# A change to a kernel

A Trainium2 kernel in raw Bass. Each change is traced through the code before it is run; then its result is given, and at the end why.

## The inputs

From the reference program:

~~~python
D_MODEL = 2048
BATCH = 1
SEQ = 256
DEPTH = 1
MEM_LEN = 256
N_BRANCH = 4
MIX_WIDTH = D_MODEL // 4
NSA_HEAD_DIM = 64
NSA_HEADS = MIX_WIDTH // NSA_HEAD_DIM
NSA_KV_GROUPS = 2
NSA_GQA = NSA_HEADS // NSA_KV_GROUPS
NSA_N_BRANCH = 3
NSA_CMP_LEN = 32
NSA_CMP_STRIDE = 16
NSA_SEL_BLOCK = 64
NSA_N_SEL = 16
NSA_WINDOW = 512
NSA_Q_BLOCK = 128
NSA_FORCE_SCORE = 1e6
HGRN_HEAD_DIM = 128
HGRN_HEADS = MIX_WIDTH // HGRN_HEAD_DIM
HGRN_CHUNK = 64
HGRN_F_MIN = 1e-6
POOL_WINDOWS = (2, 4, 8, 16)
POOL_GROUPS = 4
POOL_GROUP_DIM = MIX_WIDTH // POOL_GROUPS
SG_CHUNK = 128
SG_HEADS = 4
SG_HEAD_DIM = MIX_WIDTH // SG_HEADS
X_HEADS = 4
X_HEAD_DIM = 128
X_WIDTH = X_HEADS * X_HEAD_DIM
D_FF = 5632
CONV_WIDTH = 3
LN_EPS = 1e-5
NEG_INF = -1e30
DEEPNORM_ALPHA = (2 * DEPTH) ** 0.25
DEEPNORM_BETA = (8 * DEPTH) ** -0.25
W_IN_COLS = sum(IN_SPLITS)
N_MEM = 256
MLSTM_WIDTH = D_MODEL // 2
MLSTM_HEADS = 4
MLSTM_HEAD_DIM = MLSTM_WIDTH // MLSTM_HEADS
MLSTM_CHUNK = 64
def setup_inputs(seed=0):
    out = dict(first_inputs(seed))
    for name, value in second_inputs(seed + 1).items():
        if name != "x":
            out[name + "_2"] = value
    return out
def setup_inputs(seed=0):
    import zlib
    import numpy as np
    out = dict(_drawn_inputs(seed))
    spreads = {}
    factors = {'nsa_cmp_pos': 2.89,
     'hgrn_norm_g': 6.471,
     'pool_scale': 4.862,
     'sg_ln_g': 8.0,
     'sg_ln_b': 8.0,
     'sg_b': 5.568,
     'mem_ln_g': 8.0,
     'mem_ln_b': 7.231,
     'ffn_conv_b': 8.0,
     'conv_b_2': 8.0,
     'mh_g_2': 8.0,
     'rel_bias_2': 3.138}
    for name, (base, spread) in spreads.items():
        noise = np.random.default_rng([zlib.crc32(name.encode()), seed]).standard_normal(out[name].shape)
        drawn = base * np.exp(spread * noise) if base else spread * noise
        out[name] = jnp.asarray(drawn.astype(out[name].dtype))
    for name, factor in factors.items():
        out[name] = (out[name] * factor).astype(out[name].dtype)
    return out
~~~

## The kernel

This version passes the check below. Parts that the changes do not touch are left out, as marked.

~~~python
from contextlib import ExitStack, contextmanager
import numpy as np
import concourse.bass as bass
from concourse import mybir
F32 = mybir.dt.float32
F32R = mybir.dt.float32r
ALU = mybir.AluOpType
ACT = mybir.ActivationFunctionType
AX = mybir.AxisListType.X
P = 128
T = 256
NT = T // P
D = 2048
DC = D // P
CB = 4
UNIT = CB * P
SLOTS = 4
NB = D // UNIT
# ... lines 19 to 21 left out
ALPHA = 2.0 ** 0.25
EPS = 1e-5
NEG = -1e30
FAR = 1e35
MIX = 512
C_Q, C_KV, C_HG, C_POOL, C_SG, C_MERGE = 0, 512, 1304, 3352, 3864, 4888
C2_GATE, C2_DQ = 4096, 4104
# ... lines 29 to 34 stand in the diff
          ("ffn2_in", 8 * FB), ("ffn2_out", 4 * FB)]
BASE, _n = {}, 0
for _name, _u in STAGES:
    BASE[_name] = _n
    _n += _u
UNITS = _n
FIRST_GATE = 12
# ... lines 42 to 58 left out
def shape_tables():
# ... lines 60 to 70 left out
    nsa = np.concatenate([alibi] + cmp_d, 1)
# ... lines 72 to 84 left out
    lg = 16 + (np.log(big / 16) / np.float32(np.log(2048 / 16)) * 16).astype(np.int32)
    bucket = np.where(d < 16, d, np.minimum(lg, REL - 1))
    hot = np.zeros((P, SKEW))
    hot[:REL] = (np.arange(REL)[:, None] == bucket[None, :])
    parts = {"core": core, "nsa": nsa, "level": level, "cnt": cnt, "dil": dil, "causal": causal, "hot": hot}
    at, n = {}, 0
    for k, v in parts.items():
# ... lines 92 to 97 stand in the diff
    def at(self, key, k=1):
        self.n[key] = self.n.get(key, 0) + k
        return self.n[key] + self.off.get(key, 0)
    def now(self, key):
        return self.n.get(key, 0) + self.off.get(key, 0)
    @contextmanager
    def loop(self, i, first, times, per):
# ... lines 105 to 107 left out
        for k in set(self.n) | set(per):
            assert self.n.get(k, 0) - begin.get(k, 0) == per.get(k, 0), (k, self.n.get(k, 0) - begin.get(k, 0))
            self.n[k] = begin.get(k, 0) + per.get(k, 0) * times
        self.off = {}
class Shadow:
    def __init__(self, first, end, blocks):
        self.first, self.end, self.blocks = BASE[first], BASE[end], blocks
        assert self.end - self.first == CB * len(blocks)
    def upto(self, unit, k):
        assert k <= SLOTS
# ... lines 118 to 120 left out
def two_blocks(nc, a, tables, out):
    tab_at, _ = shape_tables()
    ctx = ExitStack()
    with ctx:
        def place(name, at, shape, dt=F32):
            n = int(np.prod(shape[1:])) * 4
            assert at + n <= 229344, (name, at + n)
            return nc.alloc_sbuf_tensor_at(name, shape, dt, offset=at)
        def sem(name):
            return ctx.enter_context(nc.semaphore(name))
        KB = 1024
        W0 = 16512
        wraw = place("wraw", W0, [P, SLOTS, CB, UNIT])
        whi = place("whi", W0 + 32 * KB, [P, SLOTS, CB, UNIT], F32R)
        wlo = place("wlo", W0 + 64 * KB, [P, SLOTS, CB, UNIT], F32R)
# ... lines 136 to 149 left out
        Y1 = Y0 + 2 * KB + 5 * P * 4
# ... lines 151 to 175 left out
        m_v = place("m_v", Y1 + 14 * KB, [P, NT, MIX])
# ... lines 177 to 181 left out
        g_v = place("g_v", X0 + 8 * KB, [P, NT, MIX])
        g_g = place("g_g", X0 + 12 * KB, [P, NT, MIX])
        g_p = place("g_p", Y1 + 16 * KB, [P, 4 * T])
        g_mask = place("g_mask", Y1 + 20 * KB, [P, 7, P])
        g_norm = place("g_norm", Y1 + 24 * KB, [P, MIX])
        g_qh = place("g_qh", Y1, [P, 4 * T])
        g_kh = place("g_kh", Y1 + 4 * KB, [P, 4 * T])
        g_a = place("g_a", Y1 + 8 * KB, [P, 4, NT, P])
        g_t = place("g_t", Y1 + 12 * KB, [P, 4 * T])
        p_c = place("p_c", Z0, [P, 4, T])
        p_inv = place("p_inv", Y1, [P, 4, T])
        p_w = place("p_w", Y1 + 4 * KB, [P, 4, P])
        p_a = place("p_a", Y1 + 6 * KB, [P, 4, T])
# ... lines 195 to 205 stand in the diff
        x_k = place("x_k", Y1 + 4 * KB, [P, 4, T])
        x_v = place("x_v", Y1 + 8 * KB, [P, NT, MIX])
        x_s = place("x_s", Y1 + 12 * KB, [P, 4, T])
        x_pt = place("x_pt", Y1 + 16 * KB, [P, NT, 4 * P])
        x_v2 = place("x_v2", Y1 + 20 * KB, [P, NT, MIX])
        d_in = [[place(f"d{x}{g}", at + 4 * j * KB, [P, 4, T] if x != "v" else [P, NT, MIX]) for j, x in enumerate("qkv")]
                for g, at in ((0, X0), (1, Z0))]
# ... lines 213 to 220 left out
        l_in = [[place(f"l{x}{g}", at + 4 * j * KB, [P, 4, T] if x in "qk" else [P, NT, MIX]) for j, x in enumerate("qkvo")]
                for g, at in ((0, X0), (1, Z0))]
        l_norm = place("l_norm", Y1 + 16 * KB, [P, MIX])
# ... lines 224 to 234 left out
        l_h = place("l_h", Y1 + 10 * KB, [P, MIX])
# ... lines 236 to 243 left out
        gate_dram = nc.dram_tensor("gate_dram", [4, NB, P, 4 * T], F32)
        bias_dram = nc.dram_tensor("bias_dram", [8, P, SKEW], F32)
        loaded = [sem(f"loaded{j}") for j in range(SLOTS)]
# ... lines 247 to 249 left out
        block_saved = sem("block_saved")
# ... lines 251 to 255 left out
        operand = sem("operand")
        params_in = sem("params_in")
        params_turned = sem("params_turned")
        small_in = sem("small_in")
# ... lines 260 to 263 left out
        piece_ready = sem("piece_ready")
# ... lines 265 to 270 left out
        gate_done = sem("gate_done")
        gate_spilled = sem("gate_spilled")
        gate_loaded = [sem(f"gate_loaded{j}") for j in range(2)]
        conv_done = sem("conv_done")
        silu_done = sem("silu_done")
        silu_used = sem("silu_used")
        merge_added = sem("merge_added")
        hidden_ready = sem("hidden_ready")
        bias_out = sem("bias_out")
        answer_ready = sem("answer_ready")
# ... lines 281 to 287 stand in the diff
            return 4 * WHOLE.index(name) + n
        def col(name, c=0, n=1):
            t, r = ROW_AT[name]
            return pcol[:, t, r + c:r + c + n]
        def wide(ap, n):
            return ap.unsqueeze(2).to_broadcast([ap.shape[0], ap.shape[1], n])
# ... lines 294 to 308 left out
                     "cb2": a["conv_b_2"][0]}
        prow_src |= {f"cw{j}": a["ffn_conv_w"][0, j] for j in range(3)} | {f"c2w{j}": a["conv_w_2"][0, j] for j in range(4)}
        behind_sparse = Shadow("hgrn", "merge", [("F", g_q), ("F", g_k), ("T", g_v), ("T", g_g), ("F", p_c),
                                                 ("T", s_u), ("T", s_v)] + [("F", None)] * (4 * NB))
        behind_lstm = Shadow("mlstm1", "out2", [*zip("FFTT", l_in[1]), *zip("FFT", d_in[0]), *zip("FFT", d_in[1])])
        block = ctx.enter_context(nc.Block())
        @block.sync
# ... lines 316 to 321 stand in the diff
                    sp.wait_ge(lo_done, g - SLOTS)
                if perm:
                    for j in range(4):
                        for h in range(2):
                            sp.dma_start(wraw[:, slot, :, j * P + h * 64:j * P + h * 64 + 64],
                                         src[:, :, h * 256 + j * 64:h * 256 + j * 64 + 64]).then_inc(loaded[slot], 16)
                else:
                    sp.dma_start(wraw[:, slot, :, 0:cols], src).then_inc(loaded[slot], 16)
            def column(mat, c0, cols=UNIT, k=D, r0=0):
                for u in range(k // UNIT):
                    load(rows(mat, r0 + u * UNIT, c0, cols), cols)
            sp.dma_start(tok[:, :, :], a["x"][0].rearrange("(n p) d -> p n d", p=P)).then_inc(tokens_in, 16)
            sp.wait_ge(params_in, 16 * (len(ROWS) + 1))
# ... lines 335 to 340 stand in the diff
            column(a["xattn_v"][0], 0)
            for j in range(4):
                column(win, C_HG + j * MIX)
            column(win, C_POOL)
            column(win, C_SG)
            column(win, C_SG + MIX)
# ... lines 347 to 355 stand in the diff
                        for u in range(4):
                            load(mat[u * UNIT:(u + 1) * UNIT, bass.ds(i * 2 * UNIT + cb * UNIT, UNIT)]
                                 .rearrange("(k p) n -> p k n", p=P))
            def ffn(gate, gate_c, up, up_c, down):
                with sp.Fori(0, FB) as i, w.loop(i, 0, FB, {"unit": 8}):
                    for mat, c0 in ((gate, gate_c), (up, up_c)):
                        for u in range(4):
                            load(mat[u * UNIT:(u + 1) * UNIT, bass.ds(i * UNIT + c0, UNIT)]
                                 .rearrange("(k p) n -> p k n", p=P))
                with sp.Fori(0, FB) as i, w.loop(i, 0, FB, {"unit": 4}):
                    for cb in range(NB):
                        load(down[bass.ds(i * UNIT, UNIT), cb * UNIT:(cb + 1) * UNIT]
                             .rearrange("(k p) n -> p k n", p=P))
            square(a["w_mix_out"][0])
# ... lines 370 to 376 stand in the diff
                    column(win2, c0 + g * UNIT)
# ... lines 378 to 383 stand in the diff
                        load(rows(a["w_out_2"][0], u * UNIT, cb * UNIT))
            column(a["w_out_2"][0], 2 * UNIT)
            sp.wait_ge(piece_ready, pieces("mixed2"))
            sp.dma_start(mtok2[:, :, :], a["mem_2"][0].rearrange("(n p) d -> p n d", p=P)).then_inc(tokens_in, 16)
            column(a["w_out_2"][0], 3 * UNIT)
            column(a["xk_2"][0], 0)
            column(a["xv_2"][0], 0)
            column(a["xq_2"][0], 0)
            with sp.Fori(1, 4) as i, w.loop(i, 1, 3, {"unit": 12}):
# ... lines 393 to 397 left out
            ffn(a["w1_2"][0], 0, a["w3_2"][0], 0, a["w2_2"][0])
            assert w.n["unit"] == UNITS
            for q in range(4):
                c = slice(q * UNIT, (q + 1) * UNIT)
                sp.wait_ge(answer_ready, q + 1)
                sp.dma_start(out[0].rearrange("(n p) d -> p n d", p=P)[:, :, c], outt[:, :, c]).then_inc(out_done, 16)
# ... lines 404 to 410 stand in the diff
                                       ALU.subtract).then_inc(lo_done, 1)
        @block.scalar
        def _(act):
            w = Walk()
            def hi(n, first_load=16):
                for _ in range(n):
                    g = w.at("unit")
                    slot = (w.n["unit"] - 1) % SLOTS
                    act.wait_ge(loaded[slot], w.at(f"slot{slot}", first_load))
                    if w.n["unit"] > SLOTS:
                        act.wait_ge(unit_done, g - SLOTS)
# ... lines 422 to 436 left out
            def norm(ahead=0, units=4, more=None, late=0):
                for cb in range(4):
                    hi(more[cb] if more else ahead if cb == 3 else units)
# ... lines 440 to 442 left out
            at_unit = [behind_sparse.first]
            gates = [0]
            def fill(shadow, k):
                hi(min(at_unit[0] + SLOTS, shadow.end) - w.n["unit"])
                while shadow is behind_sparse and gates[0] < (at_unit[0] - BASE["gates"]) // CB:
                    save_gates()
                at_unit[0] = shadow.upto(at_unit[0], k)
            def save_gates():
                n = gates[0]
                if n:
                    act.wait_ge(gate_spilled, 16 * n)
                act.wait_ge(unit_done, BASE["gates"] + CB * (n + 1))
                act.activation(g_out[:, :], pair(FIRST_GATE + n), ACT.Sigmoid).then_inc(gate_done, 1)
                act.wait_ge(gate_done, n + 1)
                act.dma_start(gate_dram[n // NB, n % NB], g_out[:, :]).then_inc(gate_spilled, 16)
                gates[0] += 1
# ... lines 459 to 466 left out
            act.wait_ge(operand, after("bias"))
# ... lines 468 to 476 left out
            act.wait_ge(piece_ready, pieces("memory"))
            small(n_tab[:, :], tab("nsa"))
# ... lines 479 to 485 left out
            for j, x in enumerate((m_k, m_v)):
                act.wait_ge(block_saved, 4 + j)
                act.dma_start(kv_dram[j], x[:, :, :].rearrange("p a b -> p (a b)")).then_inc(kv_out, 16)
            fill(behind_sparse, 2)
            for g in range(2):
                for qt in range(NT):
                    for br in range(3):
                        n = NCMP if br == 0 else P * (qt + 1)
                        fill(behind_sparse, 3)
                        mapping((n_s[:, :, 0:n], n_s[:, :, 0:n], ACT.Exp))
# ... lines 496 to 501 stand in the diff
            mapping((st[:, 0:4], st[:, 0:4], ACT.Exp))
            fill(behind_sparse, 4)
            mapping((g_k[:, :, :], g_k[:, :, :], ACT.Sigmoid))
            mapping((g_p[:, :], g_k[:, :, :].rearrange("p h t -> p (h t)"), ACT.Ln))
            for l in range(8):
                h = 1 << l
                fill(behind_sparse, 3)
                v = g_p[:, :].rearrange("p (m two h) -> p m two h", two=2, h=h)
                e = g_t[:, :].rearrange("p (m two h) -> p m two h", two=2, h=h)
                mapping((e[:, :, 0, :], e[:, :, 0, :], ACT.Exp), (e[:, :, 1, :], v[:, :, 1, :], ACT.Exp))
            fill(behind_sparse, 2)
            fill(behind_sparse, 3)
# ... lines 514 to 524 stand in the diff
            fill(behind_sparse, 4)
# ... lines 526 to 538 stand in the diff
                for cb in range(NB):
                    hi(1)
# ... lines 541 to 546 stand in the diff
                    hi(6)
                    n = w.at("silu")
                    if conv:
                        act.wait_ge(conv_done, n + 1)
                        act.activation(f_a[:, :, :], f_a[:, :, :], ACT.Silu).then_inc(silu_done, 1)
                    else:
                        act.wait_ge(unit_done, BASE[name] + 8 * i + 4)
# ... lines 554 to 557 left out
                with act.Fori(0, FB - 1) as i, w.loop(i, 0, FB - 1, {"unit": 4, **{f"slot{s}": 16 for s in range(4)}}):
# ... lines 559 to 561 left out
            act.wait_ge(piece_ready, pieces("mixed"))
            act.wait_ge(kv_out, 32)
            for j, x in enumerate((x_k, x_v)):
                act.dma_start(x[:, :, :].rearrange("p a b -> p (a b)"), kv_dram[j]).then_inc(kv_in, 16)
            norm(4)
            hi(4)
            for qt in range(NT):
                mapping((x_s[:, :, :], x_s[:, :, :], ACT.Exp))
# ... lines 570 to 576 stand in the diff
            hi(8)
            mapping((l_e[:, :, :], l_e[:, :, :], ACT.Exp))
            mapping((l_e[:, :, :], l_e[:, :, :], ACT.Ln))
            at_unit[0] = behind_lstm.first
            for g in range(2):
                if g:
                    act.wait_ge(operand, after("ml0"))
                small(l_norm[:, :], a["mh_g_2"][0, g * MIX:(g + 1) * MIX].partition_broadcast(P))
# ... lines 585 to 599 left out
            for g in range(2):
                act.wait_ge(operand, after(f"ml1" if g == 0 else "di0"))
# ... lines 602 to 606 left out
                    fill(behind_lstm, 4)
                for qt in range(NT):
                    n = P * (qt + 1)
                    if g == 0:
                        fill(behind_lstm, 4)
                    else:
                        hi(3 if qt else 4)
# ... lines 614 to 619 stand in the diff
            for head in range(4):
                hi(4)
                mapping((x_s[:, 0:2, :], x_s[:, 0:2, :], ACT.Exp))
                save_turned(x_pt[:, 0, :], ps[:, PT_:PT_ + 512])
                if head < 3:
                    hi(8)
            norm(4)
# ... lines 627 to 631 left out
            assert w.n["unit"] == UNITS
        @block.tensor
        def _(pe):
            w = Walk()
            def products(parts, units, hi, lo, bank, chunk=0, fresh=True, last=True, dyn=None, first_of=None,
                         begin=0):
                for u in range(begin, units):
                    if first_of:
                        pe.wait_ge(piece_ready, pieces(first_of, u + 1))
                    pe.wait_ge(lo_done, w.at("unit"))
                    slot = (w.n["unit"] - 1) % SLOTS
                    for k in range(CB):
                        begun = set()
                        for kind, c, width, h, at in parts:
                            first = fresh and u == 0 and k == 0 and at // 512 not in begun
                            begun.add(at // 512)
                            stop = last and u == units - 1 and k == CB - 1
# ... lines 649 to 662 left out
            def column(parts=F_BLOCK, units=4, hi=act_h, lo=act_l, first_of=None, dyn=None, last=True):
                b = w.at("block")
                if w.n["block"] > 2:
                    pe.wait_ge(block_saved, b - 2)
                products(parts, units, hi, lo, ((w.n["block"] - 1) % 2) * 1024, first_of=first_of, dyn=dyn,
                         last=last)
            def fill(shadow, k):
                for unit in range(w.n["unit"], shadow.upto(w.n["unit"], k)):
                    n, u = divmod(unit - shadow.first, CB)
                    kind, place = shadow.blocks[n]
                    if u == 0:
                        b = w.at("block")
                        if b - 2 <= FIRST_GATE or shadow is not behind_sparse:
                            pe.wait_ge(block_saved, b - 2)
                        else:
                            pe.wait_ge(gate_done, b - 2 - FIRST_GATE)
                    products(F_BLOCK if kind == "F" else T_BLOCK, u + 1, act_h, act_l, ((w.n["block"] - 1) % 2) * 1024,
                             begin=u, last=u == CB - 1)
            def saved():
                pe.wait_ge(block_saved, w.now("block"))
# ... lines 683 to 705 left out
            def turn_probs(s, heads, keys):
                for kt in range(-(-keys // P)):
                    kn = min(keys, P)
                    if w.n.get("turned", 0):
# ... lines 710 to 722 left out
                x = turn(ps[:, t * P:t * P + ROW_N[t]], prow[0:ROW_N[t], t, :])
            x.then_inc(params_turned, 1)
            pe.wait_ge(operand, after("turn_params"))
            pe.wait_ge(small_in, 16 * SMALL["bias"])
            for h in range(8):
                x = mm(ps[:, h * 512:h * 512 + SKEW], b_rel[:, h:h + 1].to_broadcast([REL, P]), b_hot[:, :], True, True)
            x.then_inc(result_ready, 1)
# ... lines 730 to 735 stand in the diff
            pe.wait_ge(operand, after("memory_half"))
            turn_memory(1)
            column(KV1_BLOCK, units=2, last=False)
            norm()
            products(KV1_BLOCK, 4, act_h, act_l, 0, begin=2)
            column(hi=alt_h, lo=alt_l, first_of="memory")
            column(T_BLOCK, hi=alt_h, lo=alt_l)
# ... lines 743 to 754 left out
            fill(behind_sparse, 2)
            pe.wait_ge(left_ready, w.at("left"))
            for g in range(2):
                r = slice(64 * g, 64 * g + 64)
                for qt in range(NT):
                    for br in range(3):
# ... lines 761 to 765 left out
                        fill(behind_sparse, 3)
                        pe.wait_ge(left_ready, w.at("left"))
                        turn_probs(n_s, 4, n)
                        for j in range(4):
                            o = ps[64 * (j % 2):64 * (j % 2) + 64, PO + (j // 2) * P:PO + (j // 2) * P + P]
                            for kt in range(-(-n // P)):
                                kn = min(n, P)
# ... lines 773 to 778 stand in the diff
                for h in range(4):
                    for n in range(NT):
                        c = h * T + n * P
                        kk = g_k[:, h, n * P:n * P + P] if l < 0 else g_kh[:, c:c + P]
                        qq = g_q[:, h, n * P:n * P + P] if l < 0 else g_qh[:, c:c + P]
                        x = mm(ps[:, PC + c:PC + c + P], kk, qq, True, True)
                x.then_inc(result_ready, 1)
            fill(behind_sparse, 3)
# ... lines 787 to 790 left out
            fill(behind_sparse, 2)
            pe.wait_ge(left_ready, w.at("left"))
            for n in range(NT):
                for h in range(4):
                    o = ps[:, PC + n * 512 + h * P:PC + n * 512 + h * P + P]
                    x = mm(o, g_a[:, h, n, :], g_v[:, n, h * P:h * P + P], h == 0, n == 0)
                    if n:
                        x = mm(o, g_p[:, h * P:h * P + P], g_v[:, 0, h * P:h * P + P], False, True)
# ... lines 799 to 805 stand in the diff
            x.then_inc(result_ready, 1)
            fill(behind_sparse, 4)
            pe.wait_ge(left_ready, w.at("left"))
# ... lines 809 to 829 stand in the diff
                    column(hi=hi, lo=lo)
            def ffn(conv, first_of):
                per = {"unit": 8, "conv": 1, "silu": 1, "used": 1}
                with pe.Fori(0, FB) as i, w.loop(i, 0, FB, per):
                    if conv:
                        pe.wait_ge(conv_done, w.now("conv") + 1)
# ... lines 836 to 843 left out
                def piece(fresh, last, parity):
                    pe.wait_ge(hidden_ready, w.at("hidden"))
                    for cb in range(NB):
                        products(F_BLOCK, 1, f_h[:, parity], f_l[:, parity], cb * 1024, fresh=fresh, last=last)
                piece(True, False, 0)
                with pe.Fori(0, FB // 2 - 1) as i, w.loop(i, 0, FB // 2 - 1, {"unit": 8, "hidden": 2}):
# ... lines 850 to 865 left out
                for j in range(4):
                    for kt in range(NT):
                        x = mm(ps[:, PO + j * P:PO + j * P + P], x_v[:, kt, j * P:j * P + P],
                               x_pt[:, kt, j * P:j * P + P], j + kt == 0, kt == 1)
                x.then_inc(result_ready, 1)
            pe.wait_ge(operand, after("xa"))
# ... lines 872 to 879 stand in the diff
            mm(ps[:, PC:PC + 4], tri, l_lf[:, 0, :], True, True)
            mm(ps[:, PC + 4:PC + 8], tri, l_lf[:, 1, :], False, False)
            mm(ps[:, PC + 4:PC + 8], ones, l_lf[:, 0, :], False, True).then_inc(result_ready, 1)
            column()
            column(T_BLOCK)
            column(T_BLOCK)
# ... lines 886 to 910 left out
            for g in range(2):
# ... lines 912 to 915 left out
                for qt in range(NT):
# ... lines 917 to 922 left out
                    else:
                        assert w.n["block"] % 2 == qt
                        column(units=3, hi=alt_h, lo=alt_l, first_of="mixed2", last=False)
                    pe.wait_ge(left_ready, w.at("left"))
                    turn_probs(d_s, 4, n)
                    for j in range(4):
                        for kt in range(qt + 1):
# ... lines 930 to 935 stand in the diff
                column(hi=alt_h, lo=alt_l)
            saved()
            turn_tokens(2, mtok2)
            pe_bank = (w.n["block"] % 2) * 1024
            column(units=2, hi=alt_h, lo=alt_l, first_of="mem2", last=False)
            mean_of(ln_t)
# ... lines 942 to 975 left out
            for q in range(4):
                pe.wait_ge(piece_ready, pieces("y", q + 1))
# ... lines 978 to 982 left out
            assert w.n["unit"] == UNITS
        @block.vector
        def _(dve):
# ... lines 986 to 990 left out
            def tell(name, ins):
                told[0] += 1
                assert after(name) == told[0], name
                ins.then_inc(operand, 1)
                dve.wait_ge(operand, told[0])
# ... lines 996 to 1007 left out
            def split(hi, lo, src, name=None, piece=False):
                link(copy(hi, src))
                x = tt(lo, src, hi.bitcast(F32), ALU.subtract)
                if piece:
                    x.then_inc(piece_ready, 1)
                    dve.wait_ge(piece_ready, w.at("piece"))
# ... lines 1014 to 1017 left out
            def split_pieces(name, hi, lo, src):
                for q in range(4):
                    split(hi[:, 4 * q:4 * q + 4, :], lo[:, 4 * q:4 * q + 4, :], src(q), piece=True)
                assert w.n["piece"] == pieces(name)
            def arrived(units):
                dve.wait_ge(unit_done, w.at("unit", units))
                b = w.at("block")
                return pair(w.n["block"] - 1)
            def kept(ins):
                ins.then_inc(block_saved, 1)
                dve.wait_ge(block_saved, w.now("block"))
# ... lines 1029 to 1032 left out
            at_unit = [behind_sparse.first]
# ... lines 1034 to 1040 left out
            def fill(shadow, k):
                catch_up(shadow)
                at_unit[0] = shadow.upto(at_unit[0], k)
# ... lines 1044 to 1064 left out
            def statistics(cb, is_centred=False):
# ... lines 1066 to 1078 left out
                if cb == NB - 1:
# ... lines 1080 to 1090 left out
                elif cb < NB - 1:
# ... lines 1092 to 1101 left out
            def residuals(units, prepared=False, before_last=None):
                for cb in range(NB):
# ... lines 1104 to 1106 left out
                    if cb and units[cb] > 1:
                        link(tt(r, r, over(ln_a[:, :], 4), ALU.subtract))
                    x = tt(r, r, four(arrived(units[cb])), ALU.add)
                    if cb and units[cb] > 1:
                        x.then_inc(centred, 1)
                        dve.wait_ge(centred, w.at("centred"))
                        dve.sem_inc(block_saved, 1)
                    else:
                        kept(x)
                    if cb == NB - 1 and before_last:
                        before_last()
                    statistics(cb, cb > 0 and units[cb] > 1)
            def norm(which, hi, lo, name):
# ... lines 1120 to 1129 left out
                for q in range(4):
# ... lines 1131 to 1134 left out
                    for c4 in range(4 * q, 4 * q + 4):
                        x = dve.tensor_scalar(res[:, c4, :], res[:, c4, :], col(f"ln_g{which}", c4), col(f"ln_b{which}", c4),
                                              ALU.mult, ALU.add)
                        if name == "y" and c4 % 4 == 3:
                            x.then_inc(piece_ready, 1)
# ... lines 1140 to 1147 left out
                assert w.n["piece"] == pieces(name)
            dve.wait_ge(params_turned, 1)
            for t in range(5):
                x = copy(pcol[:, t, 0:ROW_N[t]], ps[:, t * P:t * P + ROW_N[t]])
                tell("turn_params", x) if t == 4 else link(x)
            from_pe()
            for h in range(8):
                x = copy(b_vec[:, h, :], ps[:, h * 512:h * 512 + SKEW])
# ... lines 1156 to 1161 stand in the diff
                tell("memory_half", x) if half == 0 else link(x)
                statistics(2 * half)
                statistics(2 * half + 1)
            norm(1, alt_h, alt_l, "memory")
            x = arrived(4)
            link(copy(n_kv[:, 0:3, :], x[:, 0:768].rearrange("p (s t) -> p s t", s=3)))
            kept(copy(n_v[:, 0, :, :], two(x[:, 768:1024])))
# ... lines 1169 to 1173 left out
            dve.wait_ge(small_in, 16 * SMALL["nsa"])
# ... lines 1175 to 1182 left out
            fill(behind_sparse, 2)
# ... lines 1184 to 1187 left out
            for g in range(2):
                for qt in range(NT):
                    for br in range(3):
                        n = NCMP if br == 0 else P * (qt + 1)
                        dist = n_tab[:, 2 * P + 16 * qt:2 * P + 16 * qt + n] if br == 0 else n_tab[:, 2 * P - n:2 * P]
                        fill(behind_sparse, 3)
                        from_pe()
                        for j in range(4):
                            slope = 2.0 ** -(4 * g + j + 1)
                            link(dve.scalar_tensor_tensor(n_s[:, j, 0:n], dist, -slope, ps[:, PC + j * T:PC + j * T + n],
                                                          ALU.mult, ALU.add))
                        o = 12 * g + br
                        softmax(n_s[:, :, 0:n], 4, n, gate=n_gate[:, qt, o:o + 10:3], floor=br == 0)
                    from_pe()
# ... lines 1202 to 1207 stand in the diff
            to_act(tt(e, lb, lb, ALU.subtract))
            link(dve.reciprocal(st[:, 4:8], e))
            link(tt(e, e, st[:, 4:8], ALU.mult))
            link(tt(st[:, 8:12], e, e, ALU.subtract))
            link(dve.tensor_scalar(st[:, 12:16], st[:, 8:12], -1.0, 1.0, ALU.mult, ALU.add))
            to_act(copy(g_k[:, :, :], g_k[:, :, :]))
            for h in range(4):
# ... lines 1215 to 1224 left out
            dve.wait_ge(small_in, 16 * SMALL["hgrn"])
# ... lines 1226 to 1267 left out
            dve.wait_ge(small_in, 16 * SMALL["pool"])
# ... lines 1269 to 1274 left out
            dve.wait_ge(small_in, 16 * SMALL["sgu"])
# ... lines 1276 to 1285 left out
            link(tt(s_v[:, :, :], s_v[:, :, :], over(s_g[:, :], NT), ALU.mult))
            to_pe(tt(s_v[:, :, :], s_v[:, :, :], over(s_b[:, :], NT), ALU.add))
            from_pe()
            to_pe(tt(s_wt[:, :, :], four(ps[:, PC:PC + 512]), over(tri, 4), ALU.mult))
            from_pe()
            vs = two(ps[:, PC:PC + 1024])
            for g in range(4):
                c = slice(g * P, g * P + P)
                x = dve.scalar_tensor_tensor(s_o[:, :, c], vs[:, :, c], col("sg_b", g), s_u[:, :, c], ALU.add, ALU.mult)
# ... lines 1295 to 1306 stand in the diff
                    x = four(arrived(1))
                    dve.wait_ge(gate_loaded[cb % 2], w.at(f"gates{cb % 2}", 16))
                    kept(tt(m_t[:, :, :], x, four(m_g[:, cb % 2, :]), ALU.mult))
                    sl = slice(4 * cb, 4 * cb + 4)
# ... lines 1311 to 1316 stand in the diff
                w.at("used")
                per = {"unit": 8, "silu": 1, "used": 1}
                if conv:
                    per |= {"conv": 1, "step": 7}
                with dve.Fori(0, FB) as i, w.loop(i, 0, FB, per):
                    w.at("unit", 8)
# ... lines 1323 to 1353 left out
                with dve.Fori(0, 4) as i, w.loop(i, 0, 4, {"unit": 8, "hidden": 2, "step": 2}):
# ... lines 1355 to 1358 left out
                for sl in (slice(4 * q, 4 * q + 4) for q in range(NB)):
                    x = kept_x[:, sl, :]
                    link(tt(x, act_l[:, sl, :].bitcast(F32), act_h[:, sl, :].bitcast(F32), ALU.add))
                    link(dve.tensor_scalar(x, x, ALPHA, None, ALU.mult))
                for cb in range(NB):
                    dve.wait_ge(unit_done, w.now("unit") - 3 + cb)
                    sl = slice(4 * cb, 4 * cb + 4)
                    link(tt(res[:, sl, :], kept_x[:, sl, :], four(ps[:, cb * 1024:cb * 1024 + 1024]), ALU.add))
# ... lines 1367 to 1372 stand in the diff
            for qt in range(NT):
                from_pe()
                softmax(x_s[:, :, :], 4, T, src=four(ps[:, PC:PC + 1024]))
                from_pe()
                at = (slice(None), slice(0, 4), slice(qt * P, qt * P + P))
                split(alt_h[at], alt_l[at], four(ps[:, PO:PO + 512]), "xa" if qt else None)
# ... lines 1379 to 1386 stand in the diff
            f = l_gate[:, :, 4:8]
            link(dve.tensor_scalar(l_e[:, :, :], f, -1.0, None, ALU.mult))
            to_act(tt(l_e[:, :, :], l_e[:, :, :], f, ALU.min))
            to_act(dve.tensor_scalar(l_e[:, :, :], l_e[:, :, :], 1.0, None, ALU.add))
            link(dve.tensor_scalar(l_lf[:, :, :], f, 0.0, None, ALU.min))
            to_pe(tt(l_lf[:, :, :], l_lf[:, :, :], l_e[:, :, :], ALU.subtract))
            from_pe()
            link(copy(l_cum[:, :, :], ps[:, PC:PC + 8].rearrange("p (n h) -> p n h", n=2)))
            tell("gates2", tt(l_i[:, :, :], l_gate[:, :, 0:4], l_cum[:, :, :], ALU.subtract))
# ... lines 1396 to 1398 left out
            for g in range(2):
                q, k, _, o = l_in[g]
                dve.wait_ge(small_in, 16 * SMALL[f"ml{g}"])
# ... lines 1402 to 1451 left out
            for g in range(2):
# ... lines 1453 to 1462 left out
                dve.wait_ge(small_in, 16 * SMALL[f"di{g}"])
                link(tt(d_bias[:, :, :], d_bias[:, :, :], over(d_tab[:, 1, :], 4), ALU.add))
                for qt in range(NT):
                    n = P * (qt + 1)
                    if g == 0:
                        fill(behind_lstm, 4)
                    from_pe()
                    link(tt(d_s[:, :, 0:n], four(ps[:, PC:PC + 1024])[:, :, 0:n], d_bias[:, :, T - n:T], ALU.add))
                    softmax(d_s[:, :, 0:n], 4, n, weight=over(d_tab[:, 0, T - n:T], 4))
                    from_pe()
                    x = copy(mixed_in[:, 8 + 4 * g:12 + 4 * g, qt * P:qt * P + P], four(ps[:, PO:PO + 512]))
# ... lines 1474 to 1479 stand in the diff
                kept(dve.tensor_scalar(x_k[:, :, :], four(arrived(4)), 512 ** -0.5, None, ALU.mult))
            def values_queries():
                kept(copy(x_v[:, :, :], two(arrived(4))))
                kept(copy(x_q[:, :, :], four(arrived(4))))
            def xb_piece(h):
                c = slice(4 * h, 4 * h + 4)
# ... lines 1486 to 1501 left out
            assert w.n["piece"] == pieces("xb")
# ... lines 1503 to 1506 left out
            assert w.n["unit"] == UNITS
# ... lines 1508 to 1523 left out
~~~

## The check

Each version is built for the chip and then run in the instruction-level simulator with its race detector on. The run must end, and the outputs must be finite and agree with the reference within bounds. A version can fail by a data race, a semaphore race, a deadlock, NaN or inf, wrong values, a read of memory that it has not written, or a refusal by the build. The simulator fills memory that was never written with NaN and refuses most reads of bytes that still belong to an earlier tile.

## Change 1, to the kernel above

~~~diff
--- before.py
+++ after.py
@@ -29,6 +29,8 @@
 NCMP = 15
 REL = 32
 SKEW = 384
+STOP = 99
+DUMP = {}
 STAGES = [("nsa_q", 4), ("nsa_kv", 8), ("xmem", 8), ("hgrn", 16), ("pool", 4), ("sgu", 8), ("gates", 64), ("merge", 16),
           ("mix_out", 16), ("xq", 4), ("xo", 4), ("ffn_in", 8 * FB), ("ffn_out", 4 * FB),
           ("gates2", 4), ("mlstm", 16), ("mlstm1", 16), ("dilated", 24), ("out2", 16), ("x2", 48), ("xo2", 16),
@@ -92,6 +94,8 @@
         at[k] = (n, n + v.shape[1])
         n += v.shape[1]
     return at, np.concatenate(list(parts.values()), 1).astype(np.float32)
+LIMIT = {1: 12 + 12 * 3, 4: BASE["gates"], 7: BASE["ffn_in"] + 4, 8: BASE["gates2"] + 4, 10: BASE["out2"] + 4, 99: UNITS}[STOP]
+if STOP == 4: LIMIT = BASE["merge"]
 class Walk:
     def __init__(self):
         self.n, self.off = {}, {}
@@ -195,11 +199,11 @@
         p_b = place("p_b", Y1 + 10 * KB, [P, 4, T])
         s_u = place("s_u", Z0 + 4 * KB, [P, NT, MIX])
         s_v = place("s_v", Z0 + 8 * KB, [P, NT, MIX])
-        s_w = place("s_w", Y1, [P, 4, P])
-        s_wt = place("s_wt", Y1 + 2 * KB, [P, 4, P])
-        s_g = place("s_g", Y1 + 4 * KB, [P, MIX])
-        s_b = place("s_b", Y1 + 6 * KB, [P, MIX])
-        s_o = place("s_o", Y1 + 8 * KB, [P, NT, MIX])
+        s_w = place("s_w", Y1 + 14 * KB, [P, 4, P])
+        s_wt = place("s_wt", Y1 + 16 * KB, [P, 4, P])
+        s_g = place("s_g", Y1 + 18 * KB, [P, MIX])
+        s_b = place("s_b", Y1 + 20 * KB, [P, MIX])
+        s_o = place("s_o", Y1 + 22 * KB, [P, NT, MIX])
         m_g = place("m_g", Y1, [P, 2, 4 * T])
         m_t = place("m_t", Y1 + 8 * KB, [P, 4, T])
         x_q = place("x_q", Y1, [P, 4, T])
@@ -281,7 +285,7 @@
         out_done = sem("out_done")
         OPERANDS = ["turn_params", "bias", "memory_half", "nsa", "xa", "gates2", "ml0", "ml1", "di0"]
         WHOLE = ["x", "memory", "branches", "mixed", "x1", "x2", "x3", "mixed2", "mem2", "x4", "xb", "x5", "y"]
-        SMALL = {"bias": 2, "nsa": 7, "hgrn": 9, "pool": 11, "sgu": 14, "gates2": 16, "ml0": 17, "ml1": 18, "di0": 20, "di1": 21}
+        SMALL = {"bias": 2, "nsa": 7, "hgrn": 9, "pool": 14, "sgu": 14, "gates2": 16, "ml0": 17, "ml1": 18, "di0": 20, "di1": 21}
         def after(name):
             return OPERANDS.index(name) + 1
         def pieces(name, n=4):
@@ -316,6 +320,8 @@
         def _(sp):
             w = Walk()
             def load(src, cols=UNIT, perm=False):
+                if w.n.get("unit", 0) >= LIMIT:
+                    return
                 g = w.at("unit")
                 slot = (w.n["unit"] - 1) % SLOTS
                 if w.n["unit"] > SLOTS:
@@ -335,6 +341,8 @@
             for u in range(4):
                 load(rows(win, u * UNIT, C_Q), perm=True)
             sp.dma_start(mtok[:, :, :], a["mem"][0].rearrange("(n p) d -> p n d", p=P)).then_inc(memory_in, 16)
+            if STOP < 1:
+                return
             column(win, C_KV)
             column(win, C_KV + UNIT, 280)
             column(a["xattn_k"][0], 0)
@@ -347,9 +355,13 @@
             for n in range(4):
                 for cb in range(NB):
                     column(win, C_MERGE + n * D + cb * UNIT)
+            if STOP < 5:
+                return
             with sp.Fori(0, 4) as i, w.loop(i, 0, 4, {"unit": 4}):
                 for cb in range(NB):
                     load(wb[i, :, cb * UNIT:(cb + 1) * UNIT].rearrange("(k p) n -> p k n", p=P))
+            if STOP < 6:
+                return
             def square(mat):
                 with sp.Fori(0, NB // 2) as i, w.loop(i, 0, NB // 2, {"unit": 8}):
                     for cb in range(2):
@@ -370,7 +382,11 @@
             column(a["xattn_q"][0], 0)
             for cb in range(NB):
                 column(a["xattn_o"][0], cb * UNIT, k=UNIT)
+            if STOP < 8:
+                return
             ffn(a["ffn_in"][0], 0, a["ffn_in"][0], FF, a["ffn_out"][0])
+            if STOP < 9:
+                return
             column(win2, C2_GATE, 8)
             for g in range(2):
                 for c0 in (0, 1024, 2048, 3072):
@@ -378,6 +394,8 @@
             for g in range(2):
                 for c0 in (0, 1024, 2048):
                     column(win2, C2_DQ + c0 + g * UNIT)
+            if STOP < 11:
+                return
             for units in ((0, 1, 2), (3,)):
                 for cb in range(2):
                     for u in units:
@@ -404,7 +422,8 @@
             sp.wait_ge(out_done, 16 * 4)
         @block.gpsimd
         def _(pool):
-            with pool.Fori(0, UNITS // SLOTS) as i:
+            units = LIMIT
+            with pool.Fori(0, units // SLOTS) as i:
                 for slot in range(SLOTS):
                     pool.wait_ge(hi_done, i * SLOTS + (slot + 1))
                     pool.tensor_tensor(wlo[:, slot], wraw[:, slot], whi[:, slot].bitcast(F32),
@@ -496,6 +515,8 @@
                         for kt in range(1 if br == 0 else qt + 1):
                             kn = NCMP if br == 0 else P
                             save_turned(n_pt[0:kn, kt, :], ps[0:kn, PT_:PT_ + 512])
+            if STOP < 2:
+                return
             act.wait_ge(operand, after("nsa"))
             small(g_mask[:, :, :], tab("level").rearrange("p (l n) -> p l n", l=7))
             small(g_norm[:, :], a["hgrn_norm_g"][0].partition_broadcast(P))
@@ -514,11 +535,12 @@
             mapping((g_t[:, :], ps[:, PC:PC + 1024], ACT.Square))
             mapping((st[:, 0:8], st[:, 0:8], ACT.Sqrt))
             mapping((g_g[:, :, :], g_g[:, :, :], ACT.Silu))
+            if STOP < 3:
+                return
+            fill(behind_sparse, 4)
             act.wait_ge(piece_ready, pieces("branches", 2))
             small(p_inv[:, :, :], tab("cnt").rearrange("p (g t) -> p g t", g=4))
             small(p_w[:, :, :], a["pool_w"][0].rearrange("g c d -> c g d"))
-            fill(behind_sparse, 3)
-            act.wait_ge(piece_ready, pieces("branches", 3))
             small(s_w[:, :, :], a["sg_w"][0].rearrange("g q p -> q g p"))
             small(s_g[:, :], a["sg_ln_g"][0].partition_broadcast(P))
             small(s_b[:, :], a["sg_ln_b"][0].partition_broadcast(P))
@@ -526,13 +548,14 @@
             mapping((s_u[:, :, :], s_u[:, :, :], ACT.Gelu_apprx_tanh))
             mapping((s_v[:, :, :], s_v[:, :, :], ACT.Gelu_apprx_tanh))
             mapping((st[:, 32:34], st[:, 32:34], ACT.Sqrt))
-            fill(behind_sparse, 1)
-            fill(behind_sparse, 2)
+            fill(behind_sparse, 3)
+            fill(behind_sparse, 4)
             while at_unit[0] < behind_sparse.end:
                 fill(behind_sparse, 4)
             while gates[0] < 4 * NB:
                 save_gates()
-            act.wait_ge(gate_spilled, 16 * 4 * NB)
+            if STOP < 5:
+                return
             act.wait_ge(piece_ready, pieces("branches"))
             hi(2)
             with act.Fori(0, 4) as i, w.loop(i, 0, 4, {"unit": 4, "added": 4, **{f"slot{s}": 16 for s in range(4)}}):
@@ -541,6 +564,10 @@
                     act.wait_ge(merge_added, w.at("added"))
                     act.dma_start(m_g[:, cb % 2, :], gate_dram.ap()[bass.ds(i, 1), cb].rearrange("o p n -> (o p) n")
                                   ).then_inc(gate_loaded[cb % 2], 16)
+                    if cb == 0:
+                        act.wait_ge(gate_spilled, 16 * 4 * NB)
+            if STOP < 6:
+                return
             def ffn(name, conv, ahead):
                 per = {"unit": 8, "silu": 1, **{f"slot{s}": 32 for s in range(4)}}
                 with act.Fori(0, FB) as i, w.loop(i, 0, FB, per):
@@ -570,7 +597,11 @@
                 for kt in range(NT):
                     save_turned(x_pt[:, kt, :], ps[:, PT_:PT_ + 512])
             norm(4, 0)
+            if STOP < 8:
+                return
             ffn("ffn_in", True, 4)
+            if STOP < 9:
+                return
             act.wait_ge(piece_ready, pieces("x3"))
             small(l_gb[:, :], a["gate_b_2"][0].partition_broadcast(P))
             small(l_tab[:, :], tab("causal"))
@@ -614,6 +645,8 @@
                     mapping((d_s[:, :, 0:n], d_s[:, :, 0:n], ACT.Exp))
                     for kt in range(qt + 1):
                         save_turned(d_pt[:, kt, :], ps[:, PT_:PT_ + 512])
+            if STOP < 11:
+                return
             hi(1)
             norm(more=(4, 4, 0, 4), late=2)
             hi(6)
@@ -730,6 +763,8 @@
             pe.wait_ge(operand, after("bias"))
             turn_tokens(1)
             column(first_of="x")
+            if STOP < 1:
+                return
             pe.wait_ge(memory_in, 16)
             turn_memory(0)
             column(KV0_BLOCK)
@@ -773,6 +808,8 @@
                                 v = n_vc[0:NCMP, g, :] if br == 0 else n_v[:, br - 1, kt, 64 * g:64 * g + 64]
                                 x = mm(o, v, n_pt[0:kn, kt, j * P:j * P + P], br == 0 and j < 2, br == 2 and kt == qt)
                     x.then_inc(result_ready, 1)
+            if STOP < 2:
+                return
             for l in range(-1, 7):
                 fill(behind_sparse, 4 if l < 0 else 3)
                 pe.wait_ge(left_ready, w.at("left"))
@@ -799,7 +836,9 @@
             x.then_inc(result_ready, 1)
             fill(behind_sparse, 3)
             turn_rows(g_t[:, :].rearrange("p (n c) -> p n c", n=NT), [(c * T + n * P, n, c) for c in range(4) for n in range(NT)])
-            fill(behind_sparse, 3)
+            if STOP < 3:
+                return
+            fill(behind_sparse, 4)
             pe.wait_ge(left_ready, w.at("left"))
             for g in range(4):
                 x = mm(ps[:, PC + g * T:PC + g * T + T], p_w[:, g, :], p_b[:, g, :], g % 2 == 0, True)
@@ -809,21 +848,25 @@
             for g in range(4):
                 x = turn(ps[:, PC + g * P:PC + g * P + P], s_w[:, g, :])
             x.then_inc(result_ready, 1)
-            fill(behind_sparse, 1)
+            fill(behind_sparse, 3)
             pe.wait_ge(left_ready, w.at("left"))
             for n in range(NT):
                 for g in range(4):
                     o = n * 512 + g * P
                     x = mm(ps[:, PC + o:PC + o + P], s_wt[:, g, :], s_v[:, n, g * P:g * P + P], g == 0, True)
             x.then_inc(result_ready, 1)
-            fill(behind_sparse, 2)
+            fill(behind_sparse, 4)
             turn_rows(s_o, [(c * T + n * P, n, c) for c in range(4) for n in range(NT)])
             while w.n["unit"] < behind_sparse.end:
                 fill(behind_sparse, 4)
+            if STOP < 5:
+                return
             pe.wait_ge(piece_ready, pieces("branches"))
             with pe.Fori(0, 4) as i, w.loop(i, 0, 4, {"unit": 4, "block": 4}):
                 for cb in range(NB):
                     column(units=1, hi=alt_h, lo=alt_l, dyn=i * CB)
+            if STOP < 6:
+                return
             def square(hi, lo, first_of):
                 with pe.Fori(0, 2) as i, w.loop(i, 0, 2, {"unit": 8, "block": 2}):
                     column(hi=hi, lo=lo, first_of=first_of)
@@ -872,8 +915,12 @@
             for cb in range(NB):
                 column(units=1, hi=alt_h, lo=alt_l)
             norm()
+            if STOP < 8:
+                return
             ffn(True, "x2")
             norm()
+            if STOP < 9:
+                return
             column(GATE_BLOCK, first_of="x3")
             column()
             pe.wait_ge(left_ready, w.at("left"))
@@ -930,6 +977,8 @@
                             x = mm(ps[:, PO + j * P:PO + j * P + P], v[:, kt, j * P:j * P + P],
                                    d_pt[:, kt, j * P:j * P + P], j + kt == 0, kt == qt)
                     x.then_inc(result_ready, 1)
+            if STOP < 11:
+                return
             for cb in range(2):
                 products(F_BLOCK, 4, alt_h, alt_l, cb * 1024, begin=3, first_of="mixed2")
             for cb in range(2, NB):
@@ -1156,6 +1205,10 @@
                 tell("bias", x) if h == 7 else link(x)
             turned_tokens(1, act_h, act_l, "x")
             kept(dve.tensor_scalar(n_q[:, :, :], four(arrived(4)), 0.125, None, ALU.mult))
+            if STOP < 1:
+                dve.wait_ge(block_saved, 1)
+                dve.sem_inc(operand, 1)
+                return
             for half in range(2):
                 dve.wait_ge(tokens_turned, 2 + half)
                 x = copy(res[:, 8 * half:8 * half + 8, :], ps[:, 2048:4096].rearrange("p (s t) -> p s t", s=8))
@@ -1202,6 +1255,8 @@
                     o = two(ps[:, PO:PO + 256])
                     x = copy(mixed_in[:, 2 * g:2 * g + 2, qt * P:qt * P + P], o)
                     tell("nsa", x) if g + qt == 2 else link(x)
+            if STOP < 2:
+                return
             catch_up(behind_sparse)
             assert stored[0] == FIRST_GATE - 5
             lb, e = col("lb", 0, 4), st[:, 0:4]
@@ -1295,12 +1350,15 @@
                 to_pe(x) if g == 3 else link(x)
             from_pe()
             split(alt_h[:, 12:16, :], alt_l[:, 12:16, :], four(ps[:, PC:PC + 1024]), piece=True)
-            dve.wait_ge(gate_spilled, 16 * 4 * NB)
+            if STOP < 5:
+                return
+            dve.wait_ge(gate_done, 4 * NB)
             dve.sem_inc(block_saved, 4 * NB)
             w.at("block", 4 * NB)
             w.at("unit", BASE["merge"] - BASE["gates"])
             dve.sem_inc(merge_added, 2)
             w.at("added", 2)
+            dve.wait_ge(gate_spilled, 16 * 4 * NB)
             link(dve.memset(res[:, :, :], 0.0))
             with dve.Fori(0, 4) as i, w.loop(i, 0, 4, {"unit": 4, "block": 4, "added": 4, "gates0": 32, "gates1": 32}):
                 for cb in range(NB):
@@ -1311,6 +1369,8 @@
                     tt(res[:, sl, :], res[:, sl, :], m_t[:, :, :], ALU.add).then_inc(merge_added, 1)
                     dve.wait_ge(merge_added, w.at("added"))
             split_pieces("mixed", alt_h, alt_l, lambda q: res[:, 4 * q:4 * q + 4, :])
+            if STOP < 6:
+                return
             def ffn(conv):
                 dve.sem_inc(silu_used, 1)
                 w.at("conv")
@@ -1367,6 +1427,8 @@
                     statistics(cb)
             residuals((4, 4, 4, 4))
             norm(0, act_h, act_l, "x1")
+            if STOP < 7:
+                return
             for cb in range(NB):
                 prepare(cb)
             kept(copy(x_q[:, :, :], four(arrived(4))))
@@ -1379,8 +1441,12 @@
             residuals((1, 1, 1, 1), True)
             dve.sem_inc(conv_done, 1)
             norm(2, act_h, act_l, "x2")
+            if STOP < 8:
+                return
             ffn(True)
             norm(3, act_h, act_l, "x3")
+            if STOP < 9:
+                return
             x = arrived(4)
             dve.wait_ge(small_in, 16 * SMALL["gates2"])
             kept(tt(l_gate[:, :, :], x[:, 0:128].rearrange("p (n c) -> p n c", n=2)[:, :, 0:8], over(l_gb[:, :], NT), ALU.add))
@@ -1474,6 +1540,8 @@
                     tell("di0", x) if qt and not g else link(x)
             split(alt_h[:, 12:16, :], alt_l[:, 12:16, :], mixed_in[:, 12:16, :], piece=True)
             assert w.n["piece"] == pieces("mixed2")
+            if STOP < 11:
+                return
             residuals((7, 1, 4, 4), before_last=lambda: turned_tokens(4, alt_h, alt_l, "mem2"))
             norm(4, act_h, act_l, "x4")
             def keys():
~~~

### Trace

1. The diff in order.
- Adds `STOP = 99`, `DUMP`, and `LIMIT` from `BASE` names; `load` returns at `LIMIT`; pool loops `units // SLOTS`.
- Moves `s_w`, `s_wt`, `s_g`, `s_b`, `s_o` from Y1+0..12 KB to Y1+14..26 KB.
- `SMALL["pool"]` goes 11 to 14.
- Adds `if STOP < n: return` on sp, act, pe and dve.
- act: `fill(4)` precedes the `pieces("branches", 2)` wait, the `branches, 3` wait is gone, and later fills go 1 to 3 and 2 to 4.
- act: the `gate_spilled` wait moves after the cb = 0 `m_g` load.
- pe: fills go 3 to 4, 1 to 3, 2 to 4.
- dve: waits `gate_done, 4 * NB` before the `block_saved` and `merge_added` increments, and `gate_spilled` after them.

2. STOP and LIMIT. With `STOP = 99` no printed guard (`< 1` to `< 11`) fires, and the build omits those returns. The `LIMIT` dictionary needs `gates`, `ffn_in`, `gates2`, `out2`, all in `STAGES`. It gives `LIMIT = UNITS`. The last load enters with `w.n["unit"] = UNITS - 1`, so it is issued, and loop bodies trace with smaller counts. The pool trip count is unchanged.

3. Count of smalls. hgrn ends at 9; `p_inv`, `p_w` make 11; `s_w`, `s_g`, `s_b` make 14. All five now issue together. Could dve pass the pool wait early? A wait for 11 could be filled by increments from the other three, since the Trainium skill (DMA page) says DMAs sharing a semaphore fill each other's counts. The wait is 14 × 16, the full total, so all five have landed.

4. The moved tiles: what lay there? Sizes are s_w 14..16, s_wt 16..18, s_g 18..20, s_b 20..22, s_o 22..26 KB. Pool tiles are p_inv 0..4, p_w 4..6, p_a 6..10, p_b 10..14, so early loads no longer hit pool data. The old users are g_t (12..16), g_p (16..20), g_mask (20..23.5), g_norm (24..26). Space grows no further than g_norm's end.

5. Is the wait for piece 2 enough to overwrite g_t, g_p and g_mask? Piece 2 of `branches` is the HGRN split. Its source is the PSUM that `turn_rows(g_t...)` filled, so the PE read of g_t is complete. PE read g_p (`mm(o, g_p[...` ) before that, and dve's g_mask and g_norm uses belong to the same chain. dve issues the piece increment after these on its own linked sequence. s_wt and s_o are written by dve later still. m_v (14..18) is read by the kv_dram DMA; g_t and g_p were already written over those same bytes, and the new loads come after those writers. The exact `kv_out` wait there is not printed. This closes on the ordering of g_t's and g_p's writers before piece 2.

6. Fill counts, relative to `BASE["gates"]`. The shadow starts at −28 and ends at 64. PE: 2 + 12×3 = 38, then 4 + 7×3 + 3 = 28, then 2 and 3 gives 71, R = 43. act: 2 + 36 + 4 + 8×3 + 2 + 3 = 71, R = 43. New PE steps: 4, 4, 3, 4 give 47, 51, 54, 58, then 62, 64. New act steps are 4, 4, 3, 4, the same. The old path ended 53, 57, 61, 64, so `upto` clamps at the end. Counts match; no k exceeds SLOTS.

7. Does dve need matching fills? Its blocks are the seven before the gates (`stored[0] == FIRST_GATE - 5` = 7 after NSA). Gate blocks are saved by act, and dve later adds `4 * NB` blocks in one step. It does not depend on these k values.

8. Deadlock around act's fill. At R = 43 act runs `hi` to 47, needing unit_done up to 43, all issued by PE before `turn_rows(g_t)`. It saves gates up to 43 // 4 = 10. PE's 43→47 starts block index 11, with b = 24, waiting `gate_done` 24−2−12 = 10. Met. At 47→51, PE starts index 12 and waits 11 = 47 // 4, saved by act's fill after the small loads. At 51→54, PE starts index 13 (R = 52) and waits 12 = 51 // 4. At 54→58, index 14 (R = 56) waits 13 = 54 // 4. At 58→62, index 15 (R = 60) waits 14 = 58 // 4. All are met.

9. Order across engines at those fills. PE waits left 1 (p_b), whose dve work waits for smalls; act issues these after branches 2, which needs `turn_rows(g_t)`, already issued. PE's 47→51 needs act's fill at 47, directly after the smalls. act then does Gelu, Gelu, Sqrt; dve reaches those after PE's pool result, issued before that PE fill. PE's 51→54 follows turning `s_w`, after left 2, and dve can send left 2 only after Sqrt; act then comes to its fill at 51. No circle is formed. PE reads `s_w` only after left 2, which follows dve's small wait.

10. The merge start. Previously dve and act both waited for all spills. Now dve waits `gate_done` 16: every sigmoid has finished reading its PSUM pair. The increment gives `block_saved` 12 + 16 = 28; PE's first merge block is b = 29 and waits 27. The PSUM pair is free by then. `gate_done` is attached to the activation, hence a completion signal.

11. Early `m_g` load. Trip i = 0, cb = 0 reads `gate_dram[0, 0]`. Is its spill done? `save_gates` for n = 1 waits `gate_spilled` 16, with only spill 0 issued, and n = 15 waits 240. Only spill 15, at `gate_dram[3, 3]`, can be in flight; cb = 0 touches other DRAM bytes. Before cb = 1 act waits 256. For i = 3 the wait has long passed. In SBUF, `m_g` at Y1..8 KB replaces p tiles finished before `pieces("branches")`. g_out's place is left out, but it is live with g_qh and g_kh, which cover Y1..8 KB. Overlap with g_out is therefore not possible on the printed phases.

12. `memset(res)` still follows `gate_spilled` 256, so if g_out shares res it is protected. `merge_added` gets 2 first, letting act load both `m_g` halves, but dve's multiply still waits `gate_loaded`. dve's wait for 256 needs act's spill 15 only, which is issued before act waits for anything from the merge.

13. Weighing. No certain or possible fault follows. The riskiest new accesses are the `m_g` read before all spills land, closed by `act.wait_ge(gate_spilled, 16 * n)` in `save_gates`, and `s_w`'s load over g_t, closed by the wait for branches 2. Residual doubt lies in left-out placements and waits. The forecast is a pass.

Verdict before the run: it passes the check (chance of passing: 88 in 100).

### Result

The version passed the check.

## Why change 1 passed

A near version failed with a semaphore race:

~~~text
SemaphoreRace: DVE (I-18925) waits for semaphore $116 small_in >= 176, which can be met by Activation (I-1607) (incremented it to 160), Activation (I-1608) (incremented it to 176) and also by Activation (I-1610) (incremented it to 208), Activation (I-1611) (incremented it to 224): on hardware the wait may pass after either.
~~~

From that version to this one:

~~~diff
--- before.py
+++ after.py
@@ -286,5 +286,5 @@
         OPERANDS = ["turn_params", "bias", "memory_half", "nsa", "xa", "gates2", "ml0", "ml1", "di0"]
         WHOLE = ["x", "memory", "branches", "mixed", "x1", "x2", "x3", "mixed2", "mem2", "x4", "xb", "x5", "y"]
-        SMALL = {"bias": 2, "nsa": 7, "hgrn": 9, "pool": 11, "sgu": 14, "gates2": 16, "ml0": 17, "ml1": 18, "di0": 20, "di1": 21}
+        SMALL = {"bias": 2, "nsa": 7, "hgrn": 9, "pool": 14, "sgu": 14, "gates2": 16, "ml0": 17, "ml1": 18, "di0": 20, "di1": 21}
         def after(name):
             return OPERANDS.index(name) + 1
~~~

The weak point is `small_in`. The Activation engine now issues `p_inv`, `p_w`, `s_w`, `s_g` and `s_b` together after `act.wait_ge(piece_ready, pieces("branches", 2))`; the wait for `pieces("branches", 3)` that parted them is gone. They raise the counter from 144 to 224. With `"pool": 11`, the Vector engine waits for 176 while all five may be in flight. The near version's message says this: its wait for 176 could be met by the increments to 160 and 176, and also by those to 208 and 224. The pool tables need not have landed.

`"pool": 14` makes `dve.wait_ge(small_in, 16 * SMALL["pool"])` wait for 224, the sum of everything issued so far, so no subset can meet it. The rule is in the message, and the Trainium skill's DMA page agrees: DMAs in flight on one semaphore fill each other's counts.

Early loading also needs free destinations. `s_w`, `s_g` and `s_b` moved beyond `p_b`'s end at Y1 + 14 KB, and the wait for piece 2 follows the HGRN reads of `g_t`, `g_p` and `g_mask`. In the merge, `gate_done` frees the PSUM pairs, and `gate_spilled` at 256 still precedes the load for cb = 1. The pass in the simulator does not by itself settle the chip.

The trace in hindsight. The forecast was right. Step 3 decided it: 9 + 2 + 3 = 14 loads, and 14 × 16 = 224 is the full total; the early pass that it describes for a wait for 11 is the very race the near version reports at 176. One sentence of step 2 is false in detail: the last load stands in the second `sp.Fori` of `ffn`, whose body is traced once, so it enters with a count of `UNITS - 4 * FB + 3`, not `UNITS - 1`. Both are below `LIMIT`, so the load is issued and the conclusion holds. The fill counts recount to 71 on both engines, 43 units into the gates, then 47, 51, 54, 58, 62, 64. Step 5 left the `kv_out` wait open as not printed, and step 11 inferred where `g_out` lies from lifetimes, since its placement is left out; the race detector reported nothing at either place in this run.

To carry over. When DMA loads that share one semaphore are issued together after a wait between them is removed, check that each consumer waits for the total issued so far, not for its own share, and that every destination is already free.
